# A change to a kernel

A Trainium2 kernel in Tile. Each change is traced through the code before it is run; then its result is given, and at the end why.

## The inputs

From the reference program:

~~~python
D_MODEL = 2048
BATCH = 1
SEQ = 256
DEPTH = 2
N_MIXERS = 4
EPS = 1e-6
CHUNK = 64
RET_HEADS = 8
RET_DK = D_MODEL // RET_HEADS
RET_DV = 2 * RET_DK
RET_IN = 2 * RET_HEADS * RET_DK + 2 * RET_HEADS * RET_DV
ROPE_BASE = 10000.0
CONV_WIDTH = 3
GLA_HEADS = 4
GLA_DK = D_MODEL // 2 // GLA_HEADS
GLA_DV = D_MODEL // GLA_HEADS
GLA_GATE_RANK = 16
GLA_GATE_TAU = 16.0
GLA_IN = 2 * GLA_HEADS * GLA_DK + 2 * GLA_HEADS * GLA_DV + GLA_GATE_RANK
POOL_WINDOWS = (2, 4, 8, 16)
POOL_GROUPS = len(POOL_WINDOWS)
POOL_GROUP = D_MODEL // POOL_GROUPS
D_FF = -(-8 * D_MODEL // (3 * 256)) * 256
N_RET = (DEPTH + 3) // N_MIXERS
N_CONV = (DEPTH + 2) // N_MIXERS
N_GLA = (DEPTH + 1) // N_MIXERS
N_POOL = DEPTH // N_MIXERS
kernel_name = "interleaved_hybrid_ret_conv_gla_pool_adaln"
_drawn_inputs = setup_inputs
def setup_inputs(seed: int = 0) -> dict:
    key = jax.random.key(seed)
    ks = jax.random.split(key, 20)
    D = D_MODEL
    return {
        "x": _normal(ks[0], (BATCH, SEQ, D), 1.0),
        "c": _normal(ks[1], (BATCH, D), 1.0),
        "positions": jnp.broadcast_to(jnp.arange(SEQ, dtype=jnp.int32), (BATCH, SEQ)),
        "w_mod": _normal(ks[2], (DEPTH, D, 6 * D), 0.5 * D ** -0.5),
        "b_mod": _normal(ks[3], (DEPTH, 6 * D), 0.02),
        "norm1_g": 1.0 + _normal(ks[4], (DEPTH, D), 0.02),
        "norm2_g": 1.0 + _normal(ks[5], (DEPTH, D), 0.02),
        "ret_w_in": _normal(ks[6], (N_RET, D, RET_IN), D ** -0.5),
        "ret_w_out": _normal(ks[7], (N_RET, RET_HEADS * RET_DV, D), (RET_HEADS * RET_DV) ** -0.5),
        "conv_w_in": _normal(ks[8], (N_CONV, D, 3 * D), D ** -0.5),
        "conv_w": _normal(ks[9], (N_CONV, CONV_WIDTH, D), CONV_WIDTH ** -0.5),
        "conv_w_out": _normal(ks[10], (N_CONV, D, D), D ** -0.5),
        "gla_w_in": _normal(ks[11], (N_GLA, D, GLA_IN), D ** -0.5),
        "gla_w_gate_up": _normal(ks[12], (N_GLA, GLA_GATE_RANK, GLA_HEADS * GLA_DK), GLA_GATE_RANK ** -0.5),
        "gla_b_gate": _normal(ks[13], (N_GLA, GLA_HEADS * GLA_DK), 0.02),
        "gla_w_out": _normal(ks[14], (N_GLA, GLA_HEADS * GLA_DV, D), (GLA_HEADS * GLA_DV) ** -0.5),
        "pool_w": _normal(ks[15], (N_POOL, POOL_GROUPS, POOL_GROUP, POOL_GROUP), POOL_GROUP ** -0.5),
        "pool_scale": 1.0 + _normal(ks[16], (N_POOL, D), 0.1),
        "ffn_w_in": _normal(ks[17], (DEPTH, D, 2 * D_FF), D ** -0.5),
        "ffn_w_out": _normal(ks[18], (DEPTH, D_FF, D), D_FF ** -0.5),
        "final_g": 1.0 + _normal(ks[19], (D,), 0.02),
    }
def setup_inputs(seed=0):
    import zlib
    import numpy as np
    out = dict(_drawn_inputs(seed))
    spreads = {}
    factors = {'norm1_g': 3.43, 'norm2_g': 6.381, 'final_g': 2.92}
    for name, (base, spread) in spreads.items():
        noise = np.random.default_rng([zlib.crc32(name.encode()), seed]).standard_normal(out[name].shape)
        drawn = base * np.exp(spread * noise) if base else spread * noise
        out[name] = __import__('jax').numpy.asarray(drawn.astype(out[name].dtype))
    for name, factor in factors.items():
        out[name] = (out[name] * factor).astype(out[name].dtype)
    return out
~~~

## The kernel

This version passes the check below. Parts that the changes do not touch are left out, as marked.

~~~python
import math
from contextlib import ExitStack
import numpy as np
import concourse.bass as bass
import concourse.tile as tile
from concourse import mybir
from concourse._compat import with_exitstack
F32 = mybir.dt.float32
F32R = mybir.dt.float32r
I32 = mybir.dt.int32
AF = mybir.ActivationFunctionType
ALU = mybir.AluOpType
PSUM = bass.MemoryType.PSUM
P = 128
D = 2048
S = 256
KT = D // P
DEPTH = 2
EPS = 1e-6
HEADS = 8
DK = 256
DV = 512
DFF = 5632
FT = DFF // P
CONV_W = 3
# ... lines 26 to 34 stand in the diff
TAIL_ROWS = 6
IN_SEVEN, OUT_SEVEN, TURNS_AT, BESIDE_CB, BESIDE_SUMS = (3, 4, 6), ((2, 4, 6), (2, 4, 6)), 2, 40, 48
LAST_TILES = 20, 24
STORE_AT, LOAD_AT = 0, 2
LEAD_RET, LEAD_CONV, LEAD_FFN = 6, 4, 2
AHEAD = 2
MOD_LEAD = 64
MOST = 0.045
MOD_PRIO = -300
# ... lines 44 to 49 stand in the diff
class Group:
    def __init__(self, cols, width=P, ks=range(KT)):
        self.items = [c if isinstance(c, tuple) else (c, width) for c in cols]
        self.cols, self.ks = [c for c, _ in self.items], list(ks)
        self.n = sum(w for _, w in self.items) // P
    def blocks(self):
        return [(k, c, w) for k in self.ks for c, w in self.items]
    def uses(self):
        return [(self, k, c, w) for k in self.ks for c, w in self.items]
def ret_in_groups():
    qkg, v = [], []
    for h in range(HEADS):
        q = [Q0 + h * DK + i * P for i in range(2)]
        k = [K0 + h * DK + i * P for i in range(2)]
        qkg.append([q, k, [(G0 + h * DV, DV)]])
        v.append(Group([V0 + h * DV], DV))
    done = [0] * HEADS
    spans = []
    for heads, (a, b) in SPANS:
        assert all(done[h] == a for h in heads)
        for h in heads:
            done[h] = b
        spans.append(Group([c for h in heads for part in qkg[h] for c in part], ks=range(a, b)))
    rest = [[Group(c, ks=range(done[h], KT)) for c in qkg[h]] for h in range(HEADS)]
    return spans, list(zip(rest, v))
def led(cols):
    return [Group(cols[:LEAD])] + [Group([c]) for c in cols[LEAD:]]
def out_groups(parts, tail, lead):
    cols = [c * P for c in range(KT)]
    out = []
    for ks in parts:
        led = cols[:lead]
        out.append([Group(led, ks=ks[:-tail])] + [Group([c], ks=ks[-tail:]) for c in led])
        out[-1] += [Group([c], ks=ks) for c in cols[lead:]]
# ... lines 84 to 87 left out
def head_rows():
    n = DV // P
    ks = [n * h + i for h in HEAD_ORDER for i in range(n)]
    return [ks[: len(ks) // 2], ks[len(ks) // 2 :]]
def conv_in_groups():
    return led([part * D + j * P for j in range(KT) for part in range(3)])
def ffn_in_groups():
    n = FT // 2
    cols = [[part * DFF + j * P for j in range(s * n, (s + 1) * n) for part in range(2)] for s in range(2)]
    return [led(cols[0]), [Group([c]) for c in cols[1]]]
RET_SPANS, RET_HEADS = ret_in_groups()
FIRST_KS = SPANS[0][1][1]
RET_OUT = out_groups(head_rows(), DV // P, LEAD_RET)
CONV_IN = conv_in_groups()
CONV_OUT = out_groups([range(KT)], 1, LEAD_CONV)[0]
FFN_IN = ffn_in_groups()
FFN_OUT = out_groups(halves(DFF), 2, LEAD_FFN)
# ... lines 105 to 107 left out
        self.cols, self.ks = cols, list(ks)
# ... lines 109 to 115 left out
def last_in():
    n, rows = LAST_TILES[0], [(i, [2 * i, 2 * i + 1]) for i in range(KT // 2)]
    cols = [part * DFF + j * P for j in range(n - 4, n) for part in range(2)]
# ... lines 119 to 121 left out
def last_out(part):
    first, n = part * LAST_TILES[0], LAST_TILES[part]
    order = list(range(n // 2))
    if not part:
        a, b = order[-2:]
        order = order[:5] + [a, order[6], b, order[5], order[7]]
    rows = [(i, [first + 2 * i, first + 2 * i + 1]) for i in order]
    out = []
    for c in range(0, D, 2 * DV):
        cols, rest = [c, c + DV], 0
# ... lines 132 to 155 left out
        for part in range(2):
# ... lines 157 to 166 left out
    at = 0
    for key, i, g in in_use_order():
# ... lines 169 to 183 left out
    return np.ascontiguousarray(np.concatenate(parts, axis=1).astype(np.float32))
@with_exitstack
def trunk(ctx: ExitStack, tc: tile.TileContext, x_in, c_in, pos_in, w_mod, cols_in, gain_in, tab_in, w_all, out):
    nc = tc.nc
    const = ctx.enter_context(tc.tile_pool(name="const", bufs=1))
# ... lines 189 to 192 left out
    def name(s):
        serial[0] += 1
        return f"{s}_{serial[0]}"
    def tmp(tag, shape=(P, S), dtype=F32, pool=work, bufs=None):
        return pool.tile(list(shape), dtype, tag=tag, name=name(tag), bufs=bufs)
    ctx.enter_context(tc.manual_schedule(engines={mybir.EngineType.PE}))
    ones = const.tile([P, P], F32, tag="ones", name="ones")
    nc.vector.memset(ones, 1.0)
    cb = const.tile([P, D], F32, tag="cb", name="cb")
    const.tile([P, BESIDE_CB], F32, tag="beside_cb", name="beside_cb")
    x4 = [const.tile([P, 4, S], F32, tag=f"x{i}", name=f"x{i}") for i in range(0, KT, 4)]
    x = [t[:, j, :] for t in x4 for j in range(4)]
    n_cols = cols_in.shape[1]
    cols = const.tile([P, n_cols], F32, tag="cols", name="cols")
    at = [0]
# ... lines 208 to 214 left out
    tab = const.tile([P, 1 + P], F32, tag="tab", name="tab")
    inv_freq, ident = tab[:, 0:1], tab[:, 1 : 1 + P]
    half = const.tile([P, 2], F32, tag="half", name="half")
# ... lines 218 to 220 left out
    mod_a = [[const.tile([P, KT], F32, tag=f"a{l}{i}", name=f"a{l}{i}") for i in range(2)] for l in range(DEPTH)]
    mod_s = [[const.tile([P, KT], F32, tag=f"s{l}{i}", name=f"s{l}{i}") for i in range(2)] for l in range(DEPTH)]
    mod_g = [[const.tile([P, KT], F32, tag=f"g{l}{i}", name=f"g{l}{i}") for i in range(2)] for l in range(DEPTH)]
    def mod_raw(t, pool=wpool, bufs=RAW_BUFS):
        raw = pool.tile([P, CHUNK], F32, tag="raw", name=name("raw"), bufs=bufs)
        nc.sync.dma_start(raw, w_mod[t])
        return raw
    def modulation(layer, which, j):
        t = layer * 6 * KT + which * KT + j
        raw = mod_raw(t)
        total = tmp("msum", (P, 1), bufs=4)
        with tc.high_priority(offset=MOD_PRIO):
            nc.vector.scalar_tensor_tensor(raw, raw, 1.0, cb, op0=ALU.mult, op1=ALU.mult, accum_out=total)
        b = b_mod[:, t : t + 1]
        norm = 0 if which < SH2 else 1
        if which in (SC1, SC2):
            m = tmp("mcol", (P, 1), bufs=4)
            nc.gpsimd.tensor_scalar(m, total, b, 1.0, op0=ALU.add, op1=ALU.add)
            dst = mod_a[layer][norm][:, j : j + 1]
            nc.gpsimd.tensor_tensor(dst, m, gain[norm][layer][:, j : j + 1], op=ALU.mult)
        else:
            dst = (mod_s if which in (SH1, SH2) else mod_g)[layer][norm][:, j : j + 1]
            nc.gpsimd.tensor_tensor(dst, total, b, op=ALU.add)
    todo = []
    for layer in range(DEPTH):
        order = [GT1, SC2, SH2, GT2] if layer == 0 else [SC1, SH1, GT1, SC2, SH2, GT2]
        todo += [(layer, which, j) for which in order for j in range(KT)]
    n_mod = len(todo)
    todo.reverse()
    first = RET_SPANS[0].n * FIRST_KS
    early = sum(g.n * len(g.ks) for g in RET_SPANS)
    plan_mod = [(early, 0), (1024, 18), (1984, 49), (5184, n_mod)]
    units, allowed = [0], [0.0]
    def paced(n):
        units[0] += n
        due = 0
        for (a, i), (b, j) in zip(plan_mod, plan_mod[1:]):
            if units[0] >= a:
                due = min(j, i + (units[0] - a) * (j - i) // (b - a))
        allowed[0] = min(allowed[0] + n * MOST, 2.0) if n <= 64 else 0.0
        while todo and n_mod - len(todo) < due and allowed[0] >= 1.0:
            allowed[0] -= 1.0
            modulation(*todo.pop())
    def needed(layer, which, last=KT - 1):
        while any(m[:2] == (layer, which) and m[2] <= last for m in todo):
            modulation(*todo.pop())
# ... lines 267 to 293 stand in the diff
        b = [whole[:, i : i + DV] for i in range(0, CHUNK, DV)]
        raw = whole[:, :HALF] if piece in (0, 4) else whole[:, HALF:]
        if piece == 2:
            nc.vector.tensor_tensor(differences, whole[:, DV : 3 * DV], whole[:, : 2 * DV], op=ALU.subtract)
        elif piece == 3:
            raw = differences
        elif piece == 4:
            nc.vector.tensor_tensor(b[1], b[2], differences[:, :DV], op=ALU.subtract)
        elif piece == 5:
            nc.vector.tensor_tensor(b[3], b[3], b[1], op=ALU.subtract)
            raw = b[3]
        width, at = raw.shape[1], HALF * (taken_places[0] % PLACES)
        taken_places[0] += 1
        hi, lo = [t[:, at : at + width] for t in split_weights]
        nc.scalar.copy(hi, raw)
        if between:
            between()
        nc.vector.tensor_tensor(lo, raw, hi.bitcast(F32), op=ALU.subtract)
        ready.append((hi, lo, width))
    taken_places = [0]
    split_weights = [
        wpool.tile([P, PLACES * HALF], F32R, tag=tag, name=tag) for tag in ("hi", "lo")
    ]
    prepared = [0]
    def fits():
        return prepared[0] < len(pieces) and len(ready) + 1 <= PLACES
    def take(group, k, col, width=P):
        assert order.pop() == (group, k, col, width)
        i = place[0] or 0
        if i == 0:
            if place[0] == 0:
                ready.pop(0)
            while len(ready) < 1 + AHEAD * (units[0] >= first) or units[0] >= early and fits():
                n = len(ready)
                prepare()
                if len(ready) == n:
                    break
        place[0] = (i + width) % ready[0][2]
        return [t[:, i : i + width] for t in ready[0][:2]]
    def bank():
        return ps.tile([P, 2, S], F32, tag="bank", name=name("bank"))
    asides, since = [], [0]
    def ticked(n):
        since[0] += n
        if asides and since[0] >= asides[0][0]:
            asides.pop(0)[1]()
            since[0] = 0
    def product(g, act, base=0, before=None, banks=None, last=True):
        fresh = not banks
        banks = banks or [bank() for _ in g.cols]
        for k in g.ks:
            if before:
                before(k)
            h = act[k - base]
            for c, pt in zip(g.cols, banks):
                hi, lo = take(g, k, c)
                nc.tensor.matmul(
                    pt, hi, h, start=fresh and k == g.ks[0], stop=False, skip_group_check=True
                )
                nc.tensor.matmul(
                    pt[:, 1, :], lo, h[:, 0, :], start=False, stop=last and k == g.ks[-1], skip_group_check=True
                )
            ticked(len(g.cols))
        paced(len(g.cols) * len(g.ks))
        return banks
    def thrice(o, x, w, first, last):
        (hi, lo), (w_hi, w_lo) = x, w
        nc.tensor.matmul(o, hi, w_hi, start=first, stop=False)
        nc.tensor.matmul(o, hi, w_lo, start=False, stop=False)
        nc.tensor.matmul(o, lo, w_hi, start=False, stop=last)
    def half_of(h, t):
        return [h[:, i, t * P : (t + 1) * P] for i in range(2)]
# ... lines 366 to 381 stand in the diff
                    by_token(both, hi, lo, h, k == g.ks[0], k == g.ks[-1])
                    at += 4
                    continue
                pt = banks[at // 2][:, at % 2, :]
                first, last = k == g.ks[0] and at % 2 == 0, k == g.ks[-1]
                nc.tensor.matmul(pt, hi, h[:, 0, :], start=first, stop=False, skip_group_check=True)
                nc.tensor.matmul(pt, hi, h[:, 1, :], start=False, stop=False, skip_group_check=True)
                nc.tensor.matmul(pt, lo, h[:, 0, :], start=False, stop=last, skip_group_check=True)
                at += 1
            ticked(g.n)
        paced(g.n * len(g.ks))
        return banks
    def summed(pt, dst=None, at=slice(0, S)):
        low = tmp("low", bufs=2)
        nc.scalar.copy(low[:, at], pt[:, 1, at])
        dst = tmp("sum", bufs=4) if dst is None else dst
        nc.vector.tensor_tensor(dst, pt[:, 0, at], low[:, at], op=ALU.add)
        return dst
    def split(dst, src, at=slice(None)):
        nc.scalar.copy(dst[:, 0, at], src)
        nc.vector.tensor_tensor(dst[:, 1, at], src, dst[:, 0, at].bitcast(F32), op=ALU.subtract)
    def squares(acc, t, tag="acc"):
        if acc is None:
            acc = tmp(tag, bufs=1)
            nc.scalar.activation(acc, t, AF.Square)
        else:
            sq = tmp("sq", bufs=2)
            nc.scalar.activation(sq, t, AF.Square)
            nc.vector.tensor_tensor(acc, acc, sq, op=ALU.add)
        return acc
    def norm_sums(accs, between=None):
        pt = bank()
        for i, acc in enumerate(accs):
            if i and between:
                between()
            for t in range(2):
                nc.tensor.matmul(
                    pt[:, 0, t : t + 1], acc[:, t * P : (t + 1) * P], ones[:, 0:1],
                    start=i == 0 and t == 0, stop=i == len(accs) - 1, skip_group_check=True,
                )
        return pt
    def norm_roots(pt, n):
        return roots_of(pt[:, 0, 0:2], n)
    def roots_of(total, n):
        r = tmp("rs", (P, 2), bufs=4)
        nc.vector.tensor_scalar(r, total, 1.0 / n, EPS, op0=ALU.mult, op1=ALU.add)
        r2 = tmp("rs", (P, 2), bufs=4)
        nc.gpsimd.tensor_tensor(r2, r, half, op=ALU.pow)
        return r2
    def norm_spread(r):
        pb = bank()
        for t in range(2):
            nc.tensor.matmul(
                pb[:, 0, t * P : (t + 1) * P], r[:, t : t + 1].to_broadcast([P, P]), ident, start=True, stop=True
            )
        return pb[:, 0, :]
# ... lines 438 to 463 left out
    def scaled_only(layer, norm, j):
        needed(layer, SC2 if norm else SC1, j)
        a = mod_a[layer][norm][:, j : j + 1]
        high, low = raw_all[:, j, ENDS : ENDS + S], raw_all[:, j, ENDS + S :]
        nc.scalar.activation(high, x[j], AF.Identity, scale=a)
        nc.vector.scalar_tensor_tensor(low, x[j], a, high.bitcast(F32), op0=ALU.mult, op1=ALU.subtract)
    def normed(accs, layer, norm, g):
# ... lines 471 to 475 left out
        banks = [bank().rearrange("p a b -> p (a b)")[:, : S + 2] for _ in g.cols]
        made = [0]
        def more(n):
            while made[0] < n:
                modulated(h[made[0]], made[0], root, layer, norm)
                made[0] += 1
        for k in g.ks:
            high, low = raw_all[:, k, : ENDS + S], raw_all[:, k, ENDS + S :]
# ... lines 484 to 497 left out
        def total(pt, dst=None):
# ... lines 499 to 508 left out
    def output(groups, act, which, last, after=None, base=None):
        layer, gate = which[0], mod_g[which[0]][which[1] == GT2]
        first, *groups = groups
        base, acc = first.ks[0] if base is None else base, None
        banks = product(first, act, base, last=False)
        for j, g in enumerate(groups):
            needed(*which, j)
            col = gate[:, j : j + 1]
            if last and j == KT - 1:
                (pt,) = packed(g, act, base)
                nc.vector.scalar_tensor_tensor(x[j], pt[:, 0, :], col, x[j], op0=ALU.mult, op1=ALU.add)
                acc = [acc, squares(None, x[j], "acc1")]
# ... lines 521 to 527 left out
            if last:
                acc = squares(acc, x[j])
            if after:
                after(j)
    with ExitStack() as inner:
        rm = inner.enter_context(tc.tile_pool(name="rmid", bufs=1))
        def angles():
            both = rm.tile([P, 2, S], I32, tag="mid17", name=name("angles"))
# ... lines 536 to 551 left out
            def turns(turn):
                nc.vector.tensor_scalar(k, ang, 1.0 / two_pi, turn, op0=ALU.mult, op1=ALU.add)
                nc.vector.tensor_scalar(k, k, magic, None, op0=ALU.add)
                nc.vector.tensor_scalar(k, k, -magic, None, op0=ALU.add)
            def rest_of(dst, shift):
                r = ang
                for part in parts:
                    nc.vector.scalar_tensor_tensor(dst, k, -part, r, op0=ALU.mult, op1=ALU.add)
                    r = dst
                if shift:
                    nc.vector.tensor_scalar(r, r, shift, None, op0=ALU.add)
# ... lines 563 to 570 left out
        sin = rm.tile([P, S], F32, tag="sin", name="sin")
        cos = rm.tile([P, S], F32, tag="cos", name="cos")
        ahead = {}
        free, tag_of = [f"mid{n}" for n in range(20)], {}
        def rm_tile(key, dtype=F32):
            tag_of[key] = free.pop(0)
            return rm.tile([P, 2, S], dtype, tag=tag_of[key], name=name("rm"))
        def held(key, pt):
            if key in ahead:
                nc.vector.tensor_tensor(ahead[key], ahead[key], pt, op=ALU.add)
            else:
                ahead[key] = rm_tile(key)
                nc.scalar.copy(ahead[key], pt)
        with tc.tile_pool(name="start", bufs=1) as sp:
            raws_of, totals = {}, {}
            def loaded(which, k):
                if k < KT:
                    raws_of[which, k] = mod_raw(which * KT + k, sp, START_RAWS)
            def reduced(which, k):
                if k < KT:
                    raw = raws_of.pop((which, k))
                    total = totals[which, k] = tmp("msum", (P, 1), bufs=4)
                    nc.vector.scalar_tensor_tensor(raw, raw, 1.0, cb, op0=ALU.mult, op1=ALU.mult, accum_out=total)
            def column(which, k):
                dst = (mod_a if which == SC1 else mod_s)[0][0][:, k : k + 1]
                if which == SC1:
                    scale, bias = gain[0][0][:, k : k + 1], gain_1[:, k : k + 1]
                else:
                    scale, bias = 1.0, b_mod[:, which * KT + k : which * KT + k + 1]
# ... lines 600 to 618 stand in the diff
            def both_reduced(k):
                reduced(SC1, k + 1)
                after_scale(k)
                ahead_of(k + 2)
            def after_scale(k):
                reduced(SH1, k + 1)
                if k % 2 == 0 and k + 2 < KT:
                    norm_two(k // 2 + 1)
            def ahead_of(k):
                loaded(SC1, k)
                loaded(SH1, k)
# ... lines 630 to 719 stand in the diff
                        else:
                            due.append((step[0] + 0.2 * (i - 4), lambda key=key, pt=pt: held(key, pt)))
                    due.sort(key=lambda d: d[0])
                for i, pt in enumerate(span(RET_SPANS[-1])):
                    ahead[4, i] = pt
                while due:
                    due.pop(0)[1]()
        mid = [None] * (4 * HEADS)
        rp = inner.enter_context(tc.tile_pool(name="rpool", bufs=1))
        def rope(s, tag, ours):
            a = tmp("qa", (P, 2, S), pool=rp, bufs=1)
            nc.vector.tensor_tensor(a, s, cos.unsqueeze(1).to_broadcast([P, 2, S]), op=ALU.mult)
            b = s if ours else tmp("qs", (P, 2, S), pool=rp, bufs=1)
            nc.vector.tensor_tensor(b, s, sin.unsqueeze(1).to_broadcast([P, 2, S]), op=ALU.mult)
            nc.vector.tensor_tensor(a[:, 0, :], a[:, 0, :], b[:, 1, :], op=ALU.subtract)
            nc.vector.tensor_tensor(a[:, 1, :], a[:, 1, :], b[:, 0, :], op=ALU.add)
            dst = rp.tile([P, 2, 2, S], F32R, tag=tag, name=name(tag))
            nc.scalar.copy(dst[:, 0, :, :], a)
            nc.vector.tensor_tensor(dst[:, 1, :, :], a, dst[:, 0, :, :].bitcast(F32), op=ALU.subtract)
            return dst
        def gate(s):
# ... lines 741 to 743 left out
        def values(head, g):
            pts = packed(g, h)
            v = rp.tile([P, 2, 2, DV], F32R, tag="v", name=name("v"))
            for t, pt in enumerate(pts):
                o = pt.rearrange("p a b -> p (a b)")
                nc.scalar.copy(v[:, t, 0, :], o)
                nc.vector.tensor_tensor(v[:, t, 1, :], o, v[:, t, 0, :].bitcast(F32), op=ALU.subtract)
            return v
        def scores(head, q, k):
            decay = rp.tile([P, S], F32, tag="decay", name=name("decay"), bufs=1)
            nc.sync.dma_start(decay, tab_in[:, 1 + P + head * S : 1 + P + (head + 1) * S])
            both = []
            for jt in range(2):
                at = slice(jt * P, S)
                n = S - jt * P
                pt = bank()
                for d in range(2):
                    kd = k[:, :, d, jt * P : (jt + 1) * P]
                    nc.tensor.matmul(
                        pt[:, :, at], kd[:, 0, :], q[:, :, d, at], start=d == 0, stop=False, skip_group_check=True
# ... lines 764 to 770 left out
                sp = rp.tile([P, 2, n], F32R, tag=f"sp{jt}", name=name("sp"))
# ... lines 772 to 774 left out
        def mixed(head, both, v, sg):
            total = tmp("osum", (P, 2), bufs=2)
            pts, os = [], []
            def outputs(t):
# ... lines 779 to 781 left out
                for jt in range(t + 1):
                    sp = both[jt][:, :, (t - jt) * P : (t - jt + 1) * P]
# ... lines 784 to 786 left out
                sq = rp.tile([P, DV], F32, tag="o", name=name("sq"), bufs=2)
# ... lines 788 to 806 left out
                    mid[n] = rm_tile(("mid", n), F32R)
                    split(mid[n], turned[i // 2][:, i % 2, :])
            return list(zip(STEPS, [lambda: outputs(0), last_outputs, ends]))
        def pair(head, i):
# ... lines 811 to 813 left out
            sums = packed(g, h)
            for j, pt in enumerate(sums):
                key = (head, i + j)
# ... lines 817 to 823 left out
        def projections(head):
# ... lines 825 to 827 left out
            sp = scores(head, q, k)
# ... lines 829 to 831 left out
        def ret_out(part, last):
            after = (lambda j: scaled_only(0, 1, j)) if last else None
            acc = output(RET_OUT[part], mid, (0, GT1), last, after, base=0)
# ... lines 835 to 843 left out
        acc = ret_out(1, True)
        h = rows_at(0)
    mixing = ctx.enter_context(ExitStack())
    mpool = mixing.enter_context(tc.tile_pool(name="mpool", bufs=1))
    def sums(g):
        (pt,) = product(g, h)
# ... lines 850 to 855 left out
    for part, groups in enumerate(FFN_IN):
        mid = [mpool.tile([P, 2, S], F32R, tag=f"mid{i}", name=name("mid")) for i in range(FT // 2)]
# ... lines 858 to 866 left out
        acc = output(FFN_OUT[part], mid, (0, GT2), part == 1, (lambda j: scaled_only(1, 0, j)) if part else None)
    mid = [mpool.tile([P, 2, S], F32R, tag=f"mid{i}", name=name("mid")) for i in range(KT)]
# ... lines 869 to 888 left out
    acc = output(CONV_OUT, mid, (1, GT1), True, lambda j: scaled_only(1, 1, j))
    mixing.close()
    mpool = ctx.enter_context(tc.tile_pool(name="last", bufs=1))
# ... lines 892 to 895 left out
        return [mpool.tile([P, 2, 2, S], F32R, tag=f"mid{i}", name=name("mid")) for i in range(n // 2)]
# ... lines 897 to 901 left out
        pt = bank().rearrange("p a b -> p (a b)")
# ... lines 903 to 906 left out
    in_cb = const.tile([P, D], F32R, tag="cb", name="in_cb")
# ... lines 908 to 925 left out
    def made_in_sums():
# ... lines 927 to 929 left out
        for i in IN_SEVEN:
            both = tmp("u512", (P, 2, S), pool=mpool, bufs=3)
            for n in range(2):
                k = 2 * i + n
                high, low = [h[k].bitcast(F32)[:, v, :] for v in range(2)]
# ... lines 935 to 943 left out
    def gate_stored():
        needed(1, GT2)
        pt = bank()
        nc.tensor.transpose(pt[:KT, 0, :P], mod_g[1][1], ident)
        row = tmp("row", (KT, P), pool=mpool, bufs=1)
# ... lines 949 to 956 left out
    sums_of = mpool.tile([P, 2], F32, tag="sums", name="sums")
# ... lines 958 to 964 left out
    def added(t, c, pt, last):
        u, xs = tmp("u512", (P, DV), pool=mpool, bufs=3), at(xt[t], c)
        nc.vector.tensor_tensor(u, pt, gate_of[c], op=ALU.mult)
        nc.vector.tensor_tensor(xs, xs, u, op=ALU.add)
        if not last:
            return
        nc.scalar.activation(u, xs, AF.Square, accum_out=total[:, t, c : c + 1])
        if c < 3:
            nc.vector.tensor_tensor(xs, xs, gain_of[c], op=ALU.mult)
        if c == 2:
            some = sums_of[:, t : t + 1]
            nc.gpsimd.tensor_tensor(some, total[:, t, 0:1], total[:, t, 1:2], op=ALU.add)
            nc.gpsimd.tensor_tensor(some, some, total[:, t, 2:3], op=ALU.add)
            nc.gpsimd.tensor_scalar(some, some, 1.0 / D, EPS, op0=ALU.mult, op1=ALU.add)
# ... lines 979 to 1016 left out
    def gathered(groups, act, base, sums, beside=None, mixed=None):
        ours = {(t, j): flat_bank() for t in range(2) for j in range(2)}
        banks, n = [], len(sums)
        for i, g in enumerate(groups):
            if beside:
                beside(i)
            if i == TURNS_AT and waiting:
                waiting.pop(0)()
            if isinstance(g, Seven):
                n -= 1
                banks = banks or [flat_bank() for _ in range(4)]
# ... lines 1028 to 1058 left out
    def last_input(groups, pairs, seven):
        ours, extra = gathered(groups, h, 0, in_sums)
        for (t, j), pt in ours.items():
# ... lines 1062 to 1068 left out
        def turned():
            for n, (dst, of) in enumerate(zip(pairs, seven)):
# ... lines 1071 to 1075 left out
                if of is not None:
                    both = tmp("u512", (P, 2, S), pool=mpool, bufs=3)
# ... lines 1078 to 1082 left out
        waiting.append(turned)
    def last_output(part, c, groups, act, base):
# ... lines 1085 to 1097 left out
        sums = {i: three(v) for i, v in zip(OUT_SEVEN[part], tokens_sums)}
        ours, extra = gathered(groups, act, base, sums, beside, mixed if final else None)
        if final:
            return
        for (t, j), pt in ours.items():
            nc.vector.tensor_tensor(extra[t, j], pt, extra[t, j], op=ALU.add)
        for (t, j), v in extra.items():
            gated(t, c + j, v, MOD_PRIO)
            if part:
                xs, n = at(xt[t], c + j), c + j
                nc.scalar.activation(v, xs, AF.Square, accum_out=total[:, t, n : n + 1])
                nc.vector.tensor_tensor(xs, xs, gain_of[n], op=ALU.mult)
    def first_rows(pairs):
        pending, done = [], 0
        for i, g in enumerate(LAST_FIRSTS):
            pending += [sums(g)] if i else normed(acc, 1, 1, g)
            while len(pending) >= 2:
                both = tmp("u512", (P, 2, S), pool=mpool, bufs=3)
                g1, m = both[:, 0, :], both[:, 1, :]
                silu_times(*pending[:2], g1, m)
                pending = pending[2:]
                split(pairs[done // 2][:, done % 2], m)
                done += 1
            for turn_of in turns[4 * (i - 1) : 4 * i] if i else ():
                turn_of()
    for part in range(2):
        n = LAST_TILES[part] // 2
        mid = mids(LAST_TILES[part]) if part else first_mid
        if not part:
            first_rows(mid[-2:])
            made_in_sums()
        for i, groups in enumerate(LAST_IN[part]):
            due = OUT_SEVEN[part]
            seven = [tokens_sums[due.index(q)] if q in due else None for q in (2 * i, 2 * i + 1)]
            last_input(groups, mid[2 * i : 2 * i + 2], seven)
        act = [mid[k // 2][:, k % 2] for k in range(2 * n)]
        for c, groups in enumerate(LAST_OUT[part]):
            last_output(part, 2 * c, groups, act, part * LAST_TILES[0])
    assert not todo
def kernel(**inputs):
    import concourse.bacc as bacc
    from concourse.bass_utils import run_bass_kernel_spmd
# ... lines 1140 to 1146 stand in the diff
            np.concatenate(
                [columns(a[k]) for k in ("b_mod", "norm1_g", "norm2_g", "conv_w")], axis=1
            )
        ),
        "gain_in": np.ascontiguousarray(a["final_g"].reshape(1, D)),
        "tab_in": table(),
    }
    arrays["w_all"] = laid_out(a)
    nc = bacc.Bacc("TRN2", target_bir_lowering=False, num_devices=1, dynamic_dma_scratch_size=512)
    aps = {
        k: nc.dram_tensor(k, v.shape, mybir.dt.from_np(v.dtype), kind="ExternalInput").ap() for k, v in arrays.items()
    }
    out = nc.dram_tensor("out", (2, P, D), F32, kind="ExternalOutput").ap()
    with tile.TileContext(nc) as tc:
        trunk(
            tc,
            *[aps[k] for k in ("x_in", "c_in", "pos_in", "w_mod", "cols_in", "gain_in", "tab_in", "w_all")],
            out,
        )
    r = run_bass_kernel_spmd(nc, [arrays], core_ids=[0])
    got = r.results[0]["out"]
    return np.ascontiguousarray(got.reshape(S, D))[None]
~~~

## The check

Each version is built for the chip and then run in the instruction-level simulator with its race detector on. The run must end, and the outputs must be finite and agree with the reference within bounds. A version can fail by a data race, a semaphore race, a deadlock, NaN or inf, wrong values, a read of memory that it has not written, or a refusal by the build. The simulator fills memory that was never written with NaN and refuses most reads of bytes that still belong to an earlier tile. Tile gives a tile its slot at its first write; tiles of one tag take their slots in the order in which the code first writes them, while other ready work may be reordered; a deadlock over slots is found when the kernel is built. The race detector takes semaphore waits and drains, with what follows from them, as order. Queue order serves between TensorE's matmuls and transposes, except in the row-tile case below; on another engine it does not order a compute instruction's write after an earlier compute instruction's read, whatever the distance. It also counts as data races, when nothing orders them, two engines on one PSUM bank and 32-partition quadrant, reads included; two matmuls from different row tiles of one tiling mode into one bank and quadrant; and two Pool instructions in which different Q7 cores both read or both write the same 16 partitions, the cores being counted from each operand's start partition. A wait on an engine's compute instruction covers its earlier compute instructions. Most reads of SBUF or PSUM bytes last written under another tensor's name are refused, padding included.

## Change 1, to the kernel above

~~~diff
--- before.py
+++ after.py
@@ -26,9 +26,10 @@
 ROPE_BASE = 10000.0
 CHUNK = 2048
 HALF = 1024
-SPANS = (((0, 1), (0, 2)), ((2, 3), (0, 6)), ((0, 1), (2, 10)), ((2, 3), (6, 12)), ((4,), (0, 16)))
+SPANS = (((0, 1), (0, 2)), ((2, 3), (0, 5)), ((0, 1), (2, 10)), ((2, 3), (5, 13)), ((4,), (0, 16)))
 HEAD_ORDER = (4, 0, 2, 1, 5, 3, 6, 7)
-ROW_STEPS = (1.4, 2.0)
+ROW_STEPS, ROWS_AT, PREPARED = (1.4, 1.8, 2.2), (4, 6), 1.0
+OPENING = ((4, 5, 7), (1, 3, 3, 3), ((0, 1), 4, (2, 3), 5, 7, (4, 5)), False)
 START_RAWS = 4
 LEAD = 6
 ROOTS_AT, SPREAD_AT = 1, 3
@@ -44,6 +45,7 @@
 STEPS = (8, 8, 20)
 RAW_BUFS = 4
 PLACES = 5
+FETCHED, PLAIN, WARM, ADDED = 2, 3, (5, 2, 0, 6, 4), ()
 LEFT, ENDS, EARLIER = 8, 2, 120
 Q0, K0, V0, G0 = 0, HEADS * DK, 2 * HEADS * DK, 2 * HEADS * DK + HEADS * DV
 SH1, SC1, GT1, SH2, SC2, GT2 = range(6)
@@ -267,27 +269,32 @@
     groups = [g for _, _, g in in_use_order()]
     order = [use for g in groups for use in g.uses()]
     order.reverse()
-    ready, place, raws, fetched, n_fetched = [], [None], [], [], [0]
+    ready, place, raws, fetched, n_fetched = [], [None], [], {}, [0]
     in_seven, n = set(), 0
     for g in groups:
         if isinstance(g, Seven):
             in_seven.add(n // CHUNK)
         n += g.n * P * len(g.ks)
-    pieces = [(i, p) for i in range(w_all.shape[0]) for p in ((2, 3, 4, 5) if i in in_seven else (0, 1))]
+    pieces = [(i, p) for i in range(PLAIN, w_all.shape[0]) for p in ((2, 3, 4, 5) if i in in_seven else (0, 1))]
     def fetch():
         raw = wpool.tile([P, CHUNK], F32, tag="raw", name=name("raw"), bufs=RAW_BUFS)
         nc.sync.dma_start(raw, w_all[n_fetched[0]])
+        fetched[n_fetched[0]] = raw
         n_fetched[0] += 1
-        fetched.append(raw)
+    fulls, used = {}, [0]
+    def next_raw(i=None):
+        i = used[0] if i is None else i
+        used[0] += i < PLAIN
+        while n_fetched[0] <= i + (FETCHED if i < PLAIN else 0):
+            fetch()
+        return fetched.pop(i)
     def prepare(between=None):
         if prepared[0] == len(pieces):
             return
-        _, piece = pieces[prepared[0]]
+        index, piece = pieces[prepared[0]]
         prepared[0] += 1
         if piece in (0, 2):
-            if not fetched:
-                fetch()
-            raws[:] = [fetched.pop(0)]
+            raws[:] = [next_raw(index)]
             while first <= units[0] < early and len(fetched) < RAW_BUFS - 1 and n_fetched[0] < w_all.shape[0]:
                 fetch()
         whole = raws[0]
@@ -366,16 +373,31 @@
     def by_token(banks, hi, lo, h, first, last, halves=range(2)):
         for t in halves:
             thrice(banks[t], half_of(h, t), (hi, lo), first, last)
-    def packed(g, act, base=0, before=None, between=None, banks=None):
+    def packed(g, act, base=0, before=None, between=None, banks=None, plain=()):
         banks = banks or [bank() for _ in range((g.n + 1) // 2)]
         for k in g.ks:
             if before:
                 before(k)
             h = act[k - base]
-            at = 0
+            at, raw, o = 0, next_raw() if k in plain else None, 0
             for i, (c, width) in enumerate(g.items):
                 if between and i == len(g.items) // 2:
                     between(k)
+                if raw is not None:
+                    assert order.pop() == (g, k, c, width)
+                    w, o = raw[:, o : o + width], o + width
+                    first, last = k == g.ks[0] and at % 2 == 0, k == g.ks[-1]
+                    if width == DV:
+                        for t in range(2):
+                            both = banks[at // 2 + t].rearrange("p a b -> p (a b)")
+                            nc.tensor.matmul(both, fulls[k][:, t * P : (t + 1) * P], w, start=first, stop=last)
+                        at += 4
+                        continue
+                    nc.tensor.matmul(
+                        banks[at // 2][:, at % 2, :], w, fulls[k], start=first, stop=last, skip_group_check=True
+                    )
+                    at += 1
+                    continue
                 hi, lo = take(g, k, c, width)
                 if width == DV:
                     both = [v.rearrange("p a b -> p (a b)") for v in banks[at // 2 : at // 2 + 2]]
@@ -600,19 +622,19 @@
                 nc.scalar.activation(dst, totals.pop((which, k)), AF.Identity, bias=bias, scale=scale)
                 return dst
             normed_x = {}
-            def norm_two(i):
+            def norm_two(i, n=2):
                 t = normed_x[i] = rm.tile([P, 2, S], F32, tag=f"mid{18 + i % 2}", name=name("two"))
-                both = x4[i // 2][:, 2 * (i % 2) : 2 * (i % 2) + 2, :]
-                nc.vector.tensor_tensor(t, both, rb.unsqueeze(1).to_broadcast([P, 2, S]), op=ALU.mult)
+                for j in range(0, 2, n):
+                    both = x4[i // 2][:, 2 * (i % 2) + j : 2 * (i % 2) + j + n, :]
+                    nc.vector.tensor_tensor(
+                        t[:, j : j + n, :], both, rb.unsqueeze(1).to_broadcast([P, n, S]), op=ALU.mult
+                    )
             def row(k):
                 a, b = (column(SC1, k), column(SH1, k)) if k else first_cols
                 t = normed_x[k // 2][:, k % 2, :]
-                full = tmp("u", bufs=3)
-                if k:
-                    nc.scalar.activation(full, t, AF.Identity, bias=b, scale=a)
-                else:
-                    nc.vector.tensor_scalar(full, t, a, b, op0=ALU.mult, op1=ALU.add)
-                nc.scalar.activation(h[k][:, 0, :], t, AF.Identity, bias=b, scale=a)
+                full = fulls[k] = tmp("u", bufs=3)
+                nc.scalar.activation(full, t, AF.Identity, bias=b, scale=a)
+                nc.scalar.copy(h[k][:, 0, :], full)
                 return lambda: nc.vector.tensor_tensor(
                     h[k][:, 1, :], full, h[k][:, 0, :].bitcast(F32), op=ALU.subtract
                 )
@@ -630,90 +652,141 @@
                 if k < FIRST_KS + 2:
                     fetch()
             with tc.manual_schedule(engines={mybir.EngineType.DVE, mybir.EngineType.Activation}):
-                c_row = sp.tile([1, D], F32, tag="raw", name=name("raw"), bufs=START_RAWS)
-                nc.sync.dma_start(c_row, c_in)
+                nc.sync.dma_start(cb[0:4, : 2 * S + 4], c_in)
                 for i in range(4):
                     nc.sync.dma_start(x4[i], x_in[:, 4 * i : 4 * i + 4, :])
+                    if i == 1:
+                        nc.sync.dma_start(cols, cols_in)
+                        nc.sync.dma_start(tab, tab_in[:, : 1 + P])
                 loaded(SC1, 0)
-                nc.sync.dma_start(cols, cols_in)
                 loaded(SH1, 0)
-                nc.sync.dma_start(tab, tab_in[:, : 1 + P])
                 fetch()
                 nc.scalar.activation(half, half, AF.Silu)
                 nc.vector.memset(half, -0.5)
-                eps = const.tile([P, 1], F32, tag="eps", name="eps")
-                nc.vector.memset(eps, EPS)
+                part = rm.tile([P, P], F32, tag="mid17", name="part")
+                nc.vector.memset(part, 1.0 / D)
                 ahead_of(1)
-                spread_c = []
-                for i in range(0, D, 2 * S):
-                    pt = bank().rearrange("p a b -> p (a b)")
-                    nc.tensor.matmul(pt, ones[0:1, :], c_row[:, i : i + 2 * S], start=True, stop=True)
-                    spread_c.append(pt)
+                idle = bank()
+                def kept_warm(n):
+                    for _ in range(n):
+                        nc.tensor.matmul(idle[:, 0, :P], ones, ones, start=True, stop=True)
+                kept_warm(WARM[0])
+                c_parts = [rm.tile([P, 2 * S], F32R, tag=f"mid{12 + i}", name=f"c_parts{i}") for i in range(2)]
+                chosen = rm.tile([P, 4, P], F32R, tag="mid15", name="chosen")
+                c_rows, unit = cb[0:4, : 2 * S], cb[0:4, 2 * S : 2 * S + 4]
+                nc.vector.tensor_copy(chosen[0:4, :, :], unit.unsqueeze(2).to_broadcast([4, 4, P]))
+                nc.scalar.copy(c_parts[0][0:4, :], c_rows)
+                nc.vector.tensor_tensor(
+                    c_parts[1][0:4, :], c_rows, c_parts[0][0:4, :].bitcast(F32), op=ALU.subtract
+                )
+                spread_c = [bank().rearrange("p a b -> p (a b)") for _ in range(4)]
+                for i, pt in enumerate(spread_c):
+                    for n in range(2):
+                        nc.tensor.matmul(pt, chosen[0:4, i, :], c_parts[n][0:4, :], start=n == 0, stop=n == 1)
+                kept_warm(WARM[1])
+                sums = bank()[:, 0, :]
+                sq = [rm.tile([P, 2, S], F32, tag=f"mid{n}", name=name("sq")) for n in range(8)]
+                half_x = [x4[n // 2][:, 2 * (n % 2) : 2 * (n % 2) + 2, :] for n in range(8)]
+                def square(n, on_dve=False):
+                    if on_dve:
+                        nc.vector.tensor_tensor(sq[n], half_x[n], half_x[n], op=ALU.mult)
+                    else:
+                        nc.scalar.activation(sq[n], half_x[n], AF.Square)
+                def summed_squares(n, left):
+                    for j in range(2):
+                        nc.tensor.matmul(
+                            sums, part, sq[n][:, j, :],
+                            start=n == left[0] and j == 0, stop=n == left[-1] and j == 1, skip_group_check=True,
+                        )
                 def silu(i):
                     nc.scalar.activation(cb[:, 2 * S * i : 2 * S * i + 2 * S], spread_c[i], AF.Silu)
-                def square(i):
-                    sq = [rm.tile([P, 2, S], F32, tag=f"mid{2 * i + n}", name=name("sq")) for n in range(2)]
-                    for n in range(2):
-                        nc.scalar.activation(sq[n], x4[i][:, 2 * n : 2 * n + 2, :], AF.Square)
-                    return sq
-                def added(a, b):
-                    for n in range(2):
-                        nc.vector.tensor_tensor(a[n], a[n], b[n], op=ALU.add)
-                acc = square(0)
-                for i in range(1, 4):
-                    added(acc, square(i))
-                for i in range(4):
-                    silu(i)
-                nc.vector.tensor_tensor(acc[0], acc[0], acc[1], op=ALU.add)
-                nc.vector.tensor_tensor(acc[0][:, 0, :], acc[0][:, 0, :], acc[0][:, 1, :], op=ALU.add)
-                pt = norm_sums([acc[0][:, 0, :]])
+                gain_1 = const.tile([P, KT], F32, tag="gain1", name="gain1")
+                on_dve, silu_after, added, SPLIT = OPENING
+                for n in range(8):
+                    if n not in on_dve:
+                        square(n)
+                    for i in range(4):
+                        if silu_after[i] == n:
+                            silu(i)
+                for a in added:
+                    if a in on_dve:
+                        square(a, True)
+                    elif isinstance(a, tuple):
+                        a, b = a
+                        nc.vector.tensor_tensor(sq[b], sq[a], sq[b], op=ALU.add)
+                left = [n for n in range(8) if n not in [a[0] for a in added if isinstance(a, tuple)]]
+                for n in left:
+                    summed_squares(n, left)
+                    kept_warm(WARM[2])
+                kept_warm(WARM[3])
+                mean = tmp("rs", (P, 2), bufs=4)
+                def diagonal():
+                    for t in range(2):
+                        s = slice(t * P, (t + 1) * P)
+                        nc.vector.scalar_tensor_tensor(
+                            part, sums[:, s], EPS, ident, op0=ALU.add, op1=ALU.mult, accum_out=mean[:, t : t + 1]
+                        )
+                if SPLIT:
+                    diagonal()
                 reduced(SC1, 0)
-                gain_1 = const.tile([P, KT], F32, tag="gain1", name="gain1")
                 nc.vector.scalar_tensor_tensor(
                     gain_1, b_mod[:, SC1 * KT : (SC1 + 1) * KT], 1.0, gain[0][0], op0=ALU.add, op1=ALU.mult
                 )
-                reduced(SH1, 0)
-                mean = tmp("rs", (P, 2), bufs=4)
-                nc.scalar.activation(mean, pt[:, 0, 0:2], AF.Identity, bias=eps, scale=1.0 / D)
+                if not SPLIT:
+                    diagonal()
                 first_cols = [column(SC1, 0)]
                 r = tmp("rs", (P, 2), bufs=4)
                 nc.gpsimd.tensor_tensor(r, mean, half, op=ALU.pow)
+                reduced(SH1, 0)
                 rb = tmp("rb", bufs=1)
                 nc.scalar.copy(rb, norm_spread(r))
-                norm_two(0)
+                kept_warm(WARM[4])
+                norm_two(0, 1)
                 first_cols.append(column(SH1, 0))
+                lows = {0: row(0)}
                 banks = [bank() for _ in range(8)]
                 def before(k):
-                    low = []
-                    prepare(lambda: low.append(row(k)))
-                    low[0]()
-                pts = packed(RET_SPANS[0], h, before=before, between=both_reduced, banks=banks)
-                prepare()
-                prepare()
+                    if k:
+                        lows[k] = row(k)
+                def between(k):
+                    lows[k]()
+                    both_reduced(k)
+                    if k == FIRST_KS - 1 and PLAIN == FIRST_KS:
+                        prepare()
+                        prepare()
+                pts = packed(RET_SPANS[0], h, before=before, between=between, banks=banks, plain=range(FIRST_KS))
                 for i, pt in enumerate(pts):
                     held(divmod(i, 4), pt)
+            def row_due(k):
+                lows[k] = row(k)
+                lows[k]()
+                ahead_of(k + 2)
             due, step = [], [0.0]
-            at = 0.0
+            at, plain_rows = 0.0, range(PLAIN - FIRST_KS)
+            if plain_rows:
+                due += [(len(plain_rows) - PREPARED + 0.5 * i, prepare) for i in range(2)]
             for k in range(FIRST_KS, KT):
-                steps = ROW_STEPS[k >= SPANS[1][1][1]]
-                due.append((at, lambda k=k: (row(k)(), ahead_of(k + 2))))
+                steps = ROW_STEPS[(k >= ROWS_AT[0]) + (k >= ROWS_AT[1])]
+                due.append((at, lambda k=k: row_due(k)))
                 due.append((at + steps / 3, lambda k=k: reduced(SC1, k + 1)))
                 due.append((at + steps * 2 / 3, lambda k=k: after_scale(k)))
                 at += steps
             for i, turn in enumerate(angles()):
                 due.append((at + (i + 1) * 0.5, turn))
-            def more(n):
-                while due and step[0] >= due[0][0]:
+            def more(n, needed=0):
+                while due and (step[0] >= due[0][0] or needed >= max(lows) + 1):
                     due.pop(0)[1]()
                 step[0] += n / (2.0 * HEADS)
-            def span(g):
+            due.sort(key=lambda d: d[0])
+            def span(g, plain=()):
                 n = g.n // 2
                 return packed(
-                    g, h, before=lambda k: more(n), between=lambda k: more(n), banks=[bank() for _ in range(n)]
+                    g, h, before=lambda k: more(n, k), between=lambda k: more(n), banks=[bank() for _ in range(n)],
+                    plain=plain,
                 )
             with tc.manual_schedule(engines={mybir.EngineType.DVE, mybir.EngineType.Activation}):
                 for (heads, _), g in zip(SPANS[1:-1], RET_SPANS[1:-1]):
-                    for i, pt in enumerate(span(g)):
+                    for i, pt in enumerate(span(g, plain_rows if g is RET_SPANS[1] else ())):
                         key = (heads[i // 4], i % 4)
                         if key not in ahead or i < 4:
                             held(key, pt)
@@ -1140,7 +1213,7 @@
     a = {k: np.asarray(v) for k, v in inputs.items()}
     arrays = {
         "x_in": np.ascontiguousarray(a["x"][0].T.reshape(KT, P, S).transpose(1, 0, 2)),
-        "c_in": np.ascontiguousarray(a["c"]),
+        "c_in": np.concatenate([a["c"].reshape(4, D // 4), np.eye(4, dtype=np.float32)], 1),
         "pos_in": np.ascontiguousarray(a["positions"]),
         "w_mod": np.ascontiguousarray(a["w_mod"].transpose(0, 2, 1)).reshape(DEPTH * 6 * KT, P, D),
         "cols_in": np.ascontiguousarray(
~~~

### Trace

1. Hunks in order.
 - Constants: `SPANS` splits heads 2,3 at 5 and 13; `ROW_STEPS` changes; `ROWS_AT`, `PREPARED`, `OPENING`, `FETCHED`, `PLAIN`, `WARM` are new.
 - `fetched` becomes a dict; `next_raw` is added; `pieces` starts at chunk 3; tag `raw`, 4 slots.
 - `packed` gains `plain`: fp32 matmuls of raw weights with `fulls[k]`.
 - `norm_two` takes a width; `row` keeps its `u` tile in `fulls`.
 - The opening is rewritten: `cb[0:4]` receives c; tags mid0-7, mid12, mid13, mid15, mid17; banks `idle`, `spread_c`, `sums`.
 - The span loops and `due` change; `c_in` becomes [4, 516].

2. `SPANS` bookkeeping. Heads 0,1 run 0-2 and 2-10; heads 2,3 run 0-5 and 5-13; the `done[h] == a` assertion holds. Spans 0 to 3 have g.n = 16 blocks, 2048 columns per k, so one chunk is one k. Span 4 has 8 blocks times 16 k, which is 8 whole chunks.
 The rest for heads 2,3 has 3 k's: q 768 columns, k 768, gate 1536. Could a 512-wide `take` straddle a 1024-wide piece? q and k together make 1536, so the gate starts at a multiple of 512, and q, k and gate together make 3072. This holds with q and k adjacent; `in_use_order` is left out, but `ret_in_groups` lists them in that order. Heads 2 and 3 together shift by 2048, so later chunks keep their alignment.

3. Chunk indices. Span 0, k=0: `next_raw()` gives i=0; k=1 gives 1; span 1, k=0 gives 2, from `plain_rows = range(1)`. The remaining pieces begin at chunk 3, which is span 1, k=1. The plain branch pops `order` for each item in the `uses()` order, so the later `take` assertion meets (span 1, k=1).

4. Slots of `raw`. The opening fetches chunks 0 and 1. `next_raw` at k=0 loops while n_fetched <= 2, fetching chunk 2. `ahead_of(2)` fetches 3, `ahead_of(3)` fetches 4 into chunk 0's slot. That DMA follows the k=0 matmuls, which need only chunk 0 and row 0.
 Span 1 starts with units[0] = 32 = first. The prepare due at 0 pops 3, leaving {2,4}, and fetches 5 into chunk 1's slot, whose readers are span 0's k=1 matmuls, already issued. Then chunk 2 is popped. The prepare due at 0.5 makes piece (3,1). At k=1 `take` prepares (4,0), pops 4 and fetches 6 and 7; chunks 2 and 3 have all their readers issued. Is there a cycle on slots? None: each wait looks back in code order.

5. Lifetime of `fulls`, tag `u`, 3 slots. Row 0 is read at span 0's k=0 and again at span 1's k=0. Rows 1 and 2 take the other slots; row 3 takes a slot whose readers are finished. With n=8, `step` grows 0.5 per call. `before(0)` runs row 2 at step 0. Row 3 is due at 1.4 and runs in `between(1)` at step 1.5, after every k=0 matmul of span 1 was issued. So ACT waits on PE work that does not depend on row 3, and no stale full tile is read.

6. Are later rows made before use? `more(n, k)` pops while `needed >= max(lows) + 1`. Row 4 is due at 2.8 and `before(3)` runs it at step 3.0. In span 2, `before(9)` has step 12 with row 9 due at 13, so it is forced; the reductions sorted ahead of it pop first. Row 12 is due at 19.6, and span 3 reaches k=12 at step 20. The rule covers every k.

7. The plain matmuls. 128-column items use `w` as stationary and `fulls[k]` [128,256] as moving; the start flag falls only on even `at`, and odd halves overwrite cleared bits. The Trainium skill's PSUM page states that first_mm clears the bits over the whole 2 KiB bank on the written quadrants and that a clear bit means overwrite. Gate items use token halves as stationary and 512 fp32 columns, exactly one bank, at `banks[at // 2 + t]`, the layout `by_token` uses. Span 1 starts groups at plain k=0 and ends them in split form at k=4, with `first` false there. Full fp32 product and three-term product estimate the same number.

8. Spreading c. `cb[0:4, :516]` holds four rows of 512 and the identity. `chosen[p,i,m] = unit[p,i]`, so `chosen[0:4,i,:]` picks row i for all 128 output partitions; hi plus lo rebuild c. Only partitions 0-3 are read, and those are written. Does `silu(0)` destroy `cb` early? It waits for `spread_c[0]`, hence for both c_parts and `chosen`; `silu(1)`, which covers columns 512-515, does too. All readers of the rows precede.

9. Squares. `left` = [1,3,5,6,7]. ACT makes 0,1,2,3,6; DVE makes 4,5,7; pairs (0,1), (2,3), (4,5) fold in. All eight are counted once, start at n=1, j=0, stop at n=7, j=1. `part` is 1/D, so `sums` is the mean square on each partition.

10. `diagonal`. Input 0 is PSUM, input 1 `ident` in SBUF: one PSUM tensor, allowed by the Trainium skill's PSUM page. Adding EPS, multiplying by the identity and summing gives token t·128+p's mean plus eps in `mean[p,t]`. The output overwrites `part`; the matmuls reading it end before `sums` can be read. `pow` with -0.5 gives the root; the removed `eps` tile has no remaining printed use. `ident` comes from `tab`, loaded earlier now.

11. Banks. `idle`, four `spread_c`, `sums`, and the spread bank make seven before the eight of span 0. `idle` is last written by `kept_warm(4)`, ahead of span 0 on PE; `silu`, `diagonal` and the `rb` copy free the others. No wait points forward.

12. Reused mid tags. c_parts, `chosen`, squares and `part` all fit the 2 KiB of `[P, 2, S]`. `held` takes mid0 onward after the squares; `angles` takes mid17 after `part`'s last write. The trunk names `sums` and `added` are rebound by later definitions, and their opening uses finish before that.

13. `norm_two(0, 1)` writes both halves before `row(0)` and `row(1)` read them; `norm_two(1)` comes from `after_scale(0)`, before row 2. `column` finds each total because `reduced` for k+1 precedes it.

14. No fault followed from the printed lines. The riskiest new access is span 1's second use of `fulls[0]`; row 3 is due at 1.4, after that k. The remaining doubt is the left-out order of head 2 and 3 groups with 768-column parts. A pass is expected.

Verdict before the run: it passes the check (chance of passing: 82 in 100).

### Result

The version passed the check. It also gave the right result on a Trainium2 chip.

## Why change 1 passed

A near version read memory that it had not written, or went out of bounds:

~~~text
RuntimeError: Attempt to read data for sbuf tensor h_99 (id: 29) accessed memory that's uninitialized
~~~

From that version to this one (the hunks that bear on the fault; 5 others are left out):

~~~diff
--- before.py
+++ after.py
@@ -737,4 +758,8 @@
                 for i, pt in enumerate(pts):
                     held(divmod(i, 4), pt)
+            def row_due(k):
+                lows[k] = row(k)
+                lows[k]()
+                ahead_of(k + 2)
             due, step = [], [0.0]
             at, plain_rows = 0.0, range(PLAIN - FIRST_KS)
@@ -743,5 +768,5 @@
             for k in range(FIRST_KS, KT):
                 steps = ROW_STEPS[(k >= ROWS_AT[0]) + (k >= ROWS_AT[1])]
-                due.append((at, lambda k=k: (row(k)(), ahead_of(k + 2))))
+                due.append((at, lambda k=k: row_due(k)))
                 due.append((at + steps / 3, lambda k=k: reduced(SC1, k + 1)))
                 due.append((at + steps * 2 / 3, lambda k=k: after_scale(k)))
@@ -749,6 +774,6 @@
             for i, turn in enumerate(angles()):
                 due.append((at + (i + 1) * 0.5, turn))
-            def more(n):
-                while due and step[0] >= due[0][0]:
+            def more(n, needed=0):
+                while due and (step[0] >= due[0][0] or needed >= max(lows) + 1):
                     due.pop(0)[1]()
                 step[0] += n / (2.0 * HEADS)
@@ -757,5 +782,5 @@
                 n = g.n // 2
                 return packed(
-                    g, h, before=lambda k: more(n), between=lambda k: more(n), banks=[bank() for _ in range(n)],
+                    g, h, before=lambda k: more(n, k), between=lambda k: more(n), banks=[bank() for _ in range(n)],
                     plain=plain,
                 )
~~~

The riskiest point is whether every row of `h` exists before a span multiplies by it. Rows 2 to 15 are written from the `due` list, whose times come from `ROW_STEPS` and `ROWS_AT`; rows 0 and 1 are written in the opening. Spans read them at the pace of `step`, which grows by 0.5 per call of `more`, so 1.0 per k, in spans 1 to 3.

Span 1 has 5 k's, so span 2 (k from 2 to 9) enters k at step k + 3. Row 8 is due at 10.8 and read at step 11. Row 9 is due at 13.0, but its k starts at step 12, and `between` reaches only 12.5.

In the near version, `more(n)` pops by time alone, so span 2 would multiply by an unwritten `h[9]`. That fits the message's uninitialized "h_99"; the message does not give the row, so `h[9]` is likely. By the same count every other row is due in time: row 12 at 19.6 against step 20.

The passing version calls `more(n, k)` and pops while `needed >= max(lows) + 1`. `row_due` records `lows[k]`, so `before(9)` pops through row 9, with `reduced(SC1, 9)` and `after_scale(8)` sorted ahead of it. The deciding rule, that the simulator refuses most reads of never-written memory, is the one that the message shows at work on `h`. The chip result is a separate pass.

The trace in hindsight. Step 6 decided it: it found row 9 due at 13 against step 12 and closed it with the `needed` test, exactly the place where the near version likely broke. Recounted: step 12 for k=9 in span 2, row 12 at 19.6 against step 20, row 4 at 2.8 against step 3.0.

Step 2 rested on the left-out `in_use_order` for the 768-column parts; the pass settles that no width straddled a piece. The slot walk of step 4 and the step counts of step 5 also recount correctly, and the pass agrees with them.

To carry over. When rows are produced from a timed list and consumed by loops whose lengths change, compute the due time and the consuming step for every row, and look for a test that forces a late row before its read.
